# A change to a kernel

A Trainium2 kernel in Tile. Each change is traced through the code before it is run; then its result is given, and at the end why.

## The inputs

From the reference program:

~~~python
D_MODEL = 1024
BATCH = 1
SEQ = 256
DEPTH = 1
DEC_BATCH = 1
DEC_SEQ = 1024
PAST_LEN = 512
GRID_W = 64
MIX_WIDTH = D_MODEL
H_A = 4
DK_A = MIX_WIDTH // 8
DV_A = MIX_WIDTH // 8
H_B = 4
D_HEAD_B = MIX_WIDTH // 16
D_FF = ((8 * D_MODEL // 3 + 127) // 128) * 128
HGRN_CHUNK = 32
Q_BLOCK = 128
ROPE_THETA = 10000.0
N_MOD = 9
EPS = 1e-6
kernel_name = "hymba_hgrn2_diffattn_macaron_dit_step"
_drawn_inputs = setup_inputs
def setup_inputs(seed: int = 0) -> dict:
    key = jax.random.key(seed)
    ks = jax.random.split(key, 24)
    f32 = jnp.float32
    def nrm(k, shape, s=1.0):
        return s * jax.random.normal(k, shape, f32)
    mix_in = 3 * H_A * DK_A + 2 * H_A * DV_A + 3 * H_B * 2 * D_HEAD_B
    mix_out = H_A * DV_A + H_B * 2 * D_HEAD_B
    return {
        "x_prompt": nrm(ks[0], (BATCH, SEQ, D_MODEL)),
        "x_sample": nrm(ks[1], (DEC_BATCH, DEC_SEQ, D_MODEL)),
        "c": nrm(ks[2], (DEC_BATCH, D_MODEL)),
        "cache_attn_k": nrm(ks[3], (DEC_BATCH, DEPTH, PAST_LEN, H_B, 2, D_HEAD_B)),
        "cache_attn_v": nrm(ks[4], (DEC_BATCH, DEPTH, PAST_LEN, H_B, 2 * D_HEAD_B), 0.5),
        "state_hgrn": nrm(ks[5], (DEC_BATCH, DEPTH, 2, H_A, DK_A, DV_A), 0.5),
        "c_ctx": nrm(ks[6], (D_MODEL,)),
        "w_ada": nrm(ks[7], (DEPTH, D_MODEL, N_MOD * D_MODEL), 0.5 * D_MODEL ** -0.5),
        "b_ada": nrm(ks[8], (DEPTH, N_MOD * D_MODEL), 0.02),
        "norm_ffn1": 1.0 + nrm(ks[9], (DEPTH, D_MODEL), 0.05),
        "w_ffn1_in": nrm(ks[10], (DEPTH, D_MODEL, 2 * D_FF), D_MODEL ** -0.5),
        "w_ffn1_out": nrm(ks[11], (DEPTH, D_FF, D_MODEL), D_FF ** -0.5),
        "norm_mix": 1.0 + nrm(ks[12], (DEPTH, D_MODEL), 0.05),
        "w_mix_in": nrm(ks[13], (DEPTH, D_MODEL, mix_in), D_MODEL ** -0.5),
        "w_mix_out": nrm(ks[14], (DEPTH, mix_out, D_MODEL), mix_out ** -0.5),
        "hgrn_lb_logits": nrm(ks[15], (DEPTH + 1, H_A * DK_A), 0.5),
        "hgrn_out_norm": 1.0 + nrm(ks[16], (DEPTH, DV_A), 0.05),
        "attn_q_norm": 1.0 + nrm(ks[17], (DEPTH, D_HEAD_B), 0.05),
        "attn_k_norm": 1.0 + nrm(ks[18], (DEPTH, D_HEAD_B), 0.05),
        "attn_lambda": nrm(ks[19], (DEPTH, 4, D_HEAD_B), 0.1),
        "attn_subln": 1.0 + nrm(ks[20], (DEPTH, 2 * D_HEAD_B), 0.05),
        "norm_ffn2": 1.0 + nrm(ks[21], (DEPTH, D_MODEL), 0.05),
        "w_ffn2_in": nrm(ks[22], (DEPTH, D_MODEL, 2 * D_FF), D_MODEL ** -0.5),
        "w_ffn2_out": nrm(ks[23], (DEPTH, D_FF, D_MODEL), D_FF ** -0.5),
    }
def setup_inputs(seed=0):
    import zlib
    import numpy as np
    out = dict(_drawn_inputs(seed))
    spreads = {}
    factors = {'cache_attn_k': 5.979,
     'cache_attn_v': 4.99,
     'state_hgrn': 8.0,
     'norm_ffn1': 7.363,
     'hgrn_out_norm': 7.363,
     'attn_q_norm': 8.0,
     'attn_lambda': 8.0,
     'attn_subln': 5.978,
     'norm_ffn2': 7.132}
    for name, (base, spread) in spreads.items():
        noise = np.random.default_rng([zlib.crc32(name.encode()), seed]).standard_normal(out[name].shape)
        drawn = base * np.exp(spread * noise) if base else spread * noise
        out[name] = __import__('jax').numpy.asarray(drawn.astype(out[name].dtype))
    for name, factor in factors.items():
        out[name] = (out[name] * factor).astype(out[name].dtype)
    return out
~~~

## The kernel

This version passes the check below. Parts that the changes do not touch are left out, as marked.

~~~python
from collections import deque
from contextlib import ExitStack
import numpy as np
import concourse.bass as bass
import concourse.tile as tile
from concourse import mybir
F32 = mybir.dt.float32
F32R = mybir.dt.float32r
U8 = mybir.dt.uint8
AF = mybir.ActivationFunctionType
ALU = mybir.AluOpType
AX = mybir.AxisListType
PSUM = bass.MemoryType.PSUM
DRAM = bass.MemoryType.DRAM
P = 128
D = 1024
KD = D // P
NS, NP, NC = 1024, 256, 512
NT = NS + NP
TT = NT // P
FF = 2816
NF = FF // P
EPS = 1e-6
LAM_INIT = 0.2
CH = [(0, 512), (512, 512), (1024, 256)]
COND = [0, 0, 1]
FGROUPS = [(f, f + 1) for f in range(0, NF, 2)]
def sub(a, off, dims):
    return bass.AP(tensor=a.tensor, offset=a.offset + off,
                   ap=[list(a.ap[0])] + [list(d) for d in dims])
class Engine:
    def __init__(self, tc, eng):
        self.tc, self.eng, self.pinned = tc, eng, False
    def __getattr__(self, name):
        f = getattr(self.eng, name)
        def call(*a, **k):
            r = f(*a, **k)
            if self.pinned and r is not None:
                self.tc.keep_in_program_order(r)
            return r
        return call
class Engines:
    def __init__(self, tc):
        for n in ("tensor", "vector", "scalar", "gpsimd", "sync"):
            setattr(self, n, Engine(tc, getattr(tc.nc, n)))
    def pin(self, *names):
        for n in ("tensor", "vector", "scalar", "gpsimd", "sync"):
            getattr(self, n).pinned = n in names
class Kern:
    def __init__(self, tc, ins, outs):
        self.tc, self.nc, self.i, self.o = tc, Engines(tc), ins, outs
        self.wq, self.wready, self.side = deque(), deque(), []
        self.h, self.hgen = [None] * 3, [None] * 3
    def pool(self, name, space=None, side=None):
        kw = {} if space is None else {"space": space}
        if space != DRAM:
            kw["reuse_waits"] = "tile"
        if side is not None:
            kw["side"] = side
        return self.tc.tile_pool(name=name, bufs=1, **kw)
    def bank(self, name, cols=512, ps=None):
        pool, bufs = ps or self.ps
        t = pool.tile([P, 512], F32, tag="b", bufs=bufs, name=name)
        return t[:, :cols]
    def wload(self):
        nc = self.nc
        src, name = self.wq.popleft()
        shape = list(src.shape)
        raw = self.wp.tile(shape, F32, tag="wr", bufs=2, name=name + "r")
        nc.sync.dma_start(raw, src)
        hi = self.wp.tile(shape, F32R, tag="wh", bufs=4, name=name + "h")
        nc.scalar.copy(hi, raw)
        lo = self.wp.tile(shape, F32R, tag="wl", bufs=4, name=name + "l")
        nc.gpsimd.tensor_tensor(lo, raw, hi.bitcast(F32), op=ALU.subtract)
        self.wready.append((hi, lo))
    def ahead(self, n):
        while len(self.wready) < n and self.wq:
            self.wload()
    def wpop(self):
        self.ahead(1)
        return self.wready.popleft()
    def wcols(self, w, k0, nk, col, m, name):
        self.wq.append((w[0, k0 * P:(k0 + nk) * P, col:col + m].rearrange("(k p) m -> p k m", p=P), name))
    def tick(self):
        for g in list(self.side):
            if next(g, self) is self:
                self.side.remove(g)
    def finish(self, g):
        if g in self.side:
            for _ in g:
                pass
            self.side.remove(g)
    def finish_all(self):
        while self.side:
            self.tick()
    def mm3(self, out, pairs):
        nc = self.nc
        n = len(pairs)
        for j, (sh, sl, mh, ml) in enumerate(pairs):
            nc.tensor.matmul(out, sh, mh, start=j == 0, stop=False)
            nc.tensor.matmul(out, sh, ml, start=False, stop=False)
            nc.tensor.matmul(out, sl, mh, start=False, stop=j == n - 1)
    def setup(self, cp, tp):
        nc, i = self.nc, self.i
        cc = tp.tile([16, P], F32, tag="cc", bufs=1, name="cc")
        nc.scalar.dma_start(cc[0:8, :], i["c"].rearrange("o (r c) -> (o r) c", c=P))
        nc.scalar.dma_start(cc[8:16, :], i["c_ctx"].rearrange("(r c) -> r c", c=P))
        self.ident = cp.tile([P, P], F32, name="ident")
        nc.sync.dma_start(self.ident, i["c_ident"])
        self.ones = cp.tile([P, P], F32, name="ones")
        nc.gpsimd.memset(self.ones, 1.0)
        self.nh = cp.tile([P, 8], F32, name="nh")
        nc.gpsimd.memset(self.nh, -0.5)
        vec = tp.tile([104, P], F32, tag="vec", bufs=1, name="vec")
# ... lines 115 to 118 left out
        cs = tp.tile([16, P], F32, tag="cs", bufs=1, name="cs")
# ... lines 120 to 122 left out
        self.cst = cp.tile([P, KD, 2, 16], F32, name="cst")
# ... lines 124 to 127 left out
        self.vt = cp.tile([P, 104], F32, name="vt")
        nc.vector.tensor_copy(self.vt, pv)
        dl = cp.tile([P, 4], F32, name="dl")
        nc.vector.tensor_tensor(dl, self.vt[:, 96:100], self.vt[:, 100:104], op=ALU.subtract)
        tau = cp.tile([P, 4], F32, name="tau")
        nc.scalar.activation(tau, dl, AF.Tanh, scale=0.5)
        self.c0 = cp.tile([P, 4], F32, name="c0")
        nc.vector.tensor_scalar(self.c0, tau, 0.25, 0.75, op0=ALU.mult, op1=ALU.add)
        self.c1 = cp.tile([P, 4], F32, name="c1")
        nc.vector.tensor_scalar(self.c1, tau, -0.25, 0.25, op0=ALU.mult, op1=ALU.add)
        self.c1n = cp.tile([P, 4], F32, name="c1n")
        nc.vector.tensor_scalar(self.c1n, tau, 0.25, -0.25, op0=ALU.mult, op1=ALU.add)
        self.mt = [cp.tile([P, KD, 2], F32, name=f"mt{j}") for j in range(9)]
        self.sv = {}
        self.cp = cp
    def ada(self, tp, j, bufs):
        nc, i = self.nc, self.i
        ws = []
        def load(k):
            w = tp.tile([P, D], F32, tag="wada", bufs=bufs, name=f"wada{j}_{k}")
            nc.sync.dma_start(w, i["w_ada"][0, k * P:(k + 1) * P, j * D:(j + 1) * D])
            ws.append(w)
# ... lines 150 to 160 left out
        m = tp.tile([P, 256], F32, tag="wada", bufs=bufs, name=f"mada{j}")
# ... lines 162 to 169 left out
        if j in (1, 4, 7):
            s = self.cp.tile([P, KD, 2], F32, name=f"sv{j}")
# ... lines 172 to 176 left out
    def ada_block(self, tp, hp, b):
        nc, i = self.nc, self.i
        if b == 2:
            w = [hp.tile([P, KD, 256], F32, tag=t, name=f"wadb{t}") for t in ("hh2", "hl2")]
        else:
            w = hp.tile([P, 2, KD, 256], F32, tag=("hl1", "hh1")[b % 2], name=f"wadb{b}")
# ... lines 183 to 195 left out
        m = tp.tile([P, P], F32, tag="mada", bufs=2, name=f"madb{b}")
# ... lines 197 to 202 left out
        if b == 0:
            self.sv[0] = self.cp.tile([P, KD, 2], F32, name="sv1")
# ... lines 205 to 207 left out
    def load_x(self, c, rows):
        o, n = CH[c]
        self.rows[c] = rows
        for t, r in enumerate(rows):
            src = self.i["x_sample"][0][o + t * P:o + (t + 1) * P, :] if c < 2 else \
                self.i["x_prompt"][0][t * P:(t + 1) * P, :]
            self.nc.sync.dma_start(r, src)
    def x_sq(self, tp, c):
        ms = self.ms[c] = self.cp.tile([P, 2, 4], F32, name=f"ms{c}")
        for t, r in enumerate(self.rows[c]):
            for h in range(2):
                sq = tp.tile([P, 512], F32, tag="t", bufs=7, name=f"sqin{c}_{t}_{h}")
                self.nc.scalar.activation(sq, r[:, h * 512:(h + 1) * 512], AF.Square, accum_out=ms[:, h, t:t + 1])
    def x_T(self, xp, c):
        nc = self.nc
        n = CH[c][1]
        xt = self.x[c] = xp.tile([P, KD, n], F32, tag=f"x{c}", name=f"x{c}")
        for d in range(KD):
            b = self.bank(f"xt{c}_{d}", n)
            for t, r in enumerate(self.rows[c]):
                nc.tensor.transpose(b[:, t * P:(t + 1) * P], r[:, d * P:(d + 1) * P], self.ident)
            if d % 2 or c == 1:
                nc.vector.tensor_copy(xt[:, d], b)
            else:
                nc.scalar.copy(xt[:, d], b)
    def sumsq(self, tp, c, d):
        nc = self.nc
        n = CH[c][1]
        h = d // 4
        if d % 4 == 0:
            acc = tp.tile([P, n], F32, tag="t", bufs=7, name=f"sacc{c}_{h}")
            nc.scalar.activation(acc, self.x[c][:, d], AF.Square)
            self.acc[c] = [acc] if h == 0 else self.acc[c] + [acc]
        else:
            sq = tp.tile([P, n], F32, tag="t", bufs=7, name=f"sq{c}_{d}")
            nc.scalar.activation(sq, self.x[c][:, d], AF.Square)
            (nc.vector if h else nc.gpsimd).tensor_tensor(self.acc[c][h], self.acc[c][h], sq, op=ALU.add)
    def norm(self, tp, hp, c, which, ms=None, spill=None, step=4, lag=2):
# ... lines 246 to 259 left out
        m = tp.tile([P, 4], F32, tag="nm", bufs=2, name=f"nm{which}_{c}")
        nc.vector.tensor_scalar(m[:, :nt], ms[:, :nt], 1.0 / D, EPS, op0=ALU.mult, op1=ALU.add)
        r = tp.tile([P, 4], F32, tag="nr", bufs=2, name=f"nr{which}_{c}")
        nc.gpsimd.tensor_tensor(r[:, :nt], m[:, :nt], self.nh[:, :nt], op=ALU.pow)
        dg = tp.tile([P, nt, P], F32, tag="t", bufs=7, name=f"ndg{which}_{c}")
# ... lines 265 to 269 left out
        rb = self.bank(f"rb{which}_{c}", n)
        nc.tensor.matmul(rb, self.ones, dg.rearrange("p a b -> p (a b)"), start=True, stop=True)
        hi = hp.tile([P, KD, n], F32R, tag=f"hh{c}", name=f"hh{which}_{c}")
        lo = hp.tile([P, KD, n], F32R, tag=f"hl{c}", name=f"hl{which}_{c}")
        self.h[c] = hi, lo
        if not which:
            yield
        s, sh = self.sv[which], self.mt[3 * which]
        cd = COND[c]
        for d in range(KD):
            t = tp.tile([P, n], F32, tag="t", bufs=7, name=f"nt{which}_{c}_{d}")
            nc.vector.tensor_tensor(t, self.x[c][:, d], rb, op=ALU.mult)
            nc.scalar.activation(t, t, AF.Identity, scale=s[:, d, cd:cd + 1], bias=sh[:, d, cd:cd + 1])
            if d % 2:
                nc.vector.tensor_copy(hi[:, d], t)
                nc.vector.tensor_tensor(lo[:, d], t, hi[:, d].bitcast(F32), op=ALU.subtract)
            else:
                nc.scalar.copy(hi[:, d], t)
                nc.gpsimd.tensor_tensor(lo[:, d], t, hi[:, d].bitcast(F32), op=ALU.subtract)
            if d % step == step - 1 and d < KD - 1:
                yield
        if spill is not None:
            nc.sync.dma_start(spill[c], self.x[c])
    def start_norm(self, c, g):
        self.hgen[c] = g
        self.side.append(g)
    def need(self, c):
        if self.hgen[c] is not None:
            self.finish(self.hgen[c])
            self.hgen[c] = None
        return self.h[c]
    def ffn_units(self, win, wout, name):
        for fs in FGROUPS:
            for f in fs:
                self.wcols(win, 0, KD, f * P, P, f"{name}g{f}")
                self.wcols(win, 0, KD, FF + f * P, P, f"{name}u{f}")
            for f in fs:
                self.wq.append((wout[0, f * P:(f + 1) * P, :], f"{name}o{f}"))
    def ffn(self, tp, gp, g, name, done):
        nc = self.nc
        gt = {}
        def part_in(f, c, wg, wu):
# ... lines 312 to 315 left out
            s = tp.tile([P, n], F32, tag="t", bufs=7, name=f"{name}s{f}_{c}")
# ... lines 317 to 320 left out
            v = tp.tile([P, n], F32, tag="t", bufs=7, name=f"{name}v{f}_{c}")
            nc.vector.tensor_tensor(v, s, pu, op=ALU.mult)
            gh = gp.tile([P, n], F32R, tag=f"gh{f % 2}_{c}", name=f"{name}gh{f}_{c}")
            nc.scalar.copy(gh, v)
            gl = gp.tile([P, n], F32R, tag=f"gl{f % 2}_{c}", name=f"{name}gl{f}_{c}")
# ... lines 326 to 328 left out
        def part_out(fs, c, wo, last):
            n = CH[c][1]
            for d in range(KD):
                po = self.bank(f"{name}po{fs[0]}_{c}_{d}", n)
                ds = slice(d * P, (d + 1) * P)
                self.mm3(po, [(w[0][:, ds], w[1][:, ds], gt[f, c][0], gt[f, c][1]) for f, w in zip(fs, wo)])
                xx = self.x[c][:, d]
                nc.vector.scalar_tensor_tensor(xx, po, g[:, d, COND[c]:COND[c] + 1], xx, op0=ALU.mult, op1=ALU.add)
                if last:
                    done(c, d)
                if d % (2 if last else 4) == 1:
                    self.tick()
        for fs in FGROUPS[:-1]:
# ... lines 342 to 348 left out
            for c in range(3):
                part_out(fs, c, wo, False)
                if c == 0:
                    self.ahead(2)
# ... lines 353 to 361 left out
        wo = [self.wpop() for f in fs]
        part_out(fs, 0, wo, True)
        for c in range(1, 3):
            part_in(fs[1], c, wg, wu)
        self.ahead(2)
        for c in range(1, 3):
            part_out(fs, c, wo, True)
    def scratch(self, dp):
        self.v_d = dp.tile([P, TT, 512], F32, name="v_d")
        self.gs_d = dp.tile([P, TT, 512], F32, name="gs_d")
        self.va_d = dp.tile([P, TT, 512], F32, name="va_d")
        self.q_d = [dp.tile([P, 4, NT], F32, name=f"q_d{j}") for j in range(2)]
        self.k_d = [dp.tile([P, 4, 512 + NT], F32, name=f"k_d{j}") for j in range(2)]
        self.mo_d = [dp.tile([P, KD, NT], F32, name=f"mo_d{j}") for j in range(2)]
    def mix_consts(self, mp):
        nc, i = self.nc, self.i
        mf = self.apj.tile([P, 7, 64], F32, tag="qy", bufs=3, name="mf")
        nc.sync.dma_start(mf, i["c_mask"])
        self.mask0 = mp.tile([P, 64], F32, name="mask0")
        nc.vector.tensor_copy(self.mask0, mf[:, 0])
        self.mask = mp.tile([P, 6, 64], U8, name="mask")
        nc.vector.tensor_copy(self.mask, mf[:, 1:7])
        self.gam = mp.tile([P, P], F32, name="gam")
        nc.sync.dma_start(self.gam, i["hgrn_out_norm"][0].partition_broadcast(P))
        self.qg = mp.tile([P, 64], F32, name="qg")
        nc.sync.dma_start(self.qg, i["attn_q_norm"][0].partition_broadcast(P))
        nc.vector.tensor_scalar(self.qg, self.qg, -0.125, None, op0=ALU.mult)
        self.kg = mp.tile([P, 64], F32, name="kg")
        nc.sync.dma_start(self.kg, i["attn_k_norm"][0].partition_broadcast(P))
    def load_rope(self, mp, isk):
        self.rope = mp.tile([P, 2, 8, 64], F32, tag="rope", bufs=1, name=f"rope{isk}")
        self.nc.sync.dma_start(self.rope, self.i["c_rope"])
        r3 = self.rope.rearrange("p a t e -> p (a t) e")
        self.nc.gpsimd.tensor_tensor(r3, r3, sub(self.kg if isk else self.qg, 0, [(0, 16), (1, 64)]), op=ALU.mult)
    def tok_units(self, col, name):
        for kh in range(2):
            self.wcols(self.i["w_mix_in"], 4 * kh, 4, col, 256, f"{name}w{kh}")
    def proj_tok(self, name, emit):
        w = [self.wpop(), self.wpop()]
        for pr in range(TT // 2):
            for _ in self.proj_pair(w, name, emit, pr):
                self.tick()
            if pr == 0:
                self.ahead(2)
    def proj_pair(self, w, name, emit, pr):
        b = self.bank(f"{name}b{pr}")
        for j in range(2):
            t = 2 * pr + j
            hh, hl = self.need(t // 4)
            sl = slice(t % 4 * P, (t % 4 + 1) * P)
            self.mm3(b[:, j * 256:(j + 1) * 256],
                     [(hh[:, k, sl], hl[:, k, sl], w[k // 4][0][:, k % 4], w[k // 4][1][:, k % 4])
# ... lines 414 to 420 left out
    def proj_T(self, name, emit):
        w = self.wpop()
        for c, (o, n) in enumerate(CH):
            hh, hl = self.need(c)
            b = self.bank(f"{name}b{c}", n)
            self.mm3(b, [(w[0][:, k], w[1][:, k], hh[:, k], hl[:, k]) for k in range(KD)])
            emit(c, o, n, b)
            self.tick()
            if c == 0:
                self.ahead(3)
    def proj_v(self, ap, hp):
        nc = self.nc
        def emit(pr, b):
            st = ap.tile([P, 2, 256], F32, tag="s2", bufs=3, name=f"hv{hp}_{pr}")
            nc.scalar.copy(st.rearrange("p a b -> p (a b)"), b)
            nc.sync.dma_start(self.v_d[:, 2 * pr:2 * pr + 2, hp * 256:(hp + 1) * 256], st)
        self.proj_tok(f"hi{hp}", emit)
    def proj_g(self, ap, hp):
        nc = self.nc
        def emit(pr, b):
            st = ap.tile([P, 2, 256], F32, tag="s2", bufs=3, name=f"hg{hp}_{pr}")
            f = st.rearrange("p a b -> p (a b)")
            nc.scalar.activation(f, b, AF.Silu)
            nc.gpsimd.tensor_tensor(f.rearrange("p (a b) -> p a b", a=4), f.rearrange("p (a b) -> p a b", a=4),
                                    sub(self.gam, 0, [(0, 4), (1, P)]), op=ALU.mult)
            nc.sync.dma_start(self.gs_d[:, 2 * pr:2 * pr + 2, hp * 256:(hp + 1) * 256], st)
        self.proj_tok(f"hg{hp}", emit)
    def proj_av(self, ap, g):
        nc = self.nc
        def emit(pr, b):
            st = ap.tile([P, 2, 256], F32, tag="s2", bufs=3, name=f"av{g}_{pr}")
            nc.scalar.copy(st.rearrange("p a b -> p (a b)"), b)
            nc.sync.dma_start(self.va_d[:, 2 * pr:2 * pr + 2, g * 256:(g + 1) * 256], st)
            if pr == 4:
                nc.sync.dma_start(self.o["new_attn_v"][0, 0].rearrange("(t p) h e -> p t (h e)", p=P)
                                  [:, :, g * 256:(g + 1) * 256], st)
        return f"av{g}", emit
    def qk_T(self, ap, y, dst, g, col, name):
        nc = self.nc
# ... lines 460 to 464 left out
        hi = ap.tile([P, 512], F32R, tag="hl", bufs=4, name=name + "hi")
        nc.scalar.copy(hi, b)
        lo = ap.tile([P, 512], F32R, tag="hl", bufs=4, name=name + "lo")
        nc.vector.tensor_tensor(lo, b, hi.bitcast(F32), op=ALU.subtract)
        for s, d in ((hi, dst[0]), (lo, dst[1])):
            nc.sync.dma_start(d[:, 2 * g:2 * g + 2, col:col + 256], s.bitcast(F32).rearrange("p (a b) -> p a b", a=2))
    def proj_qk(self, ap, g, isk):
# ... lines 472 to 474 left out
        def emit(pr, b):
            n = f"{nm}{g}_{pr}"
            b3 = b.rearrange("p (a b) -> p a b", a=8)
            sq = ap.tile([P, 512], F32, tag="s2", bufs=3, name=n + "sq")
            nc.scalar.activation(sq, b, AF.Square)
            m = ap.tile([P, 8], F32, tag="qm", bufs=2, name=n + "m")
            nc.vector.reduce_sum(m, sq.rearrange("p (a b) -> p a b", a=8), axis=AX.X)
            nc.vector.tensor_scalar(m, m, 1.0 / 64, EPS, op0=ALU.mult, op1=ALU.add)
            r = ap.tile([P, 8], F32, tag="qr", bufs=2, name=n + "r")
            nc.gpsimd.tensor_tensor(r, m, self.nh, op=ALU.pow)
            yield
            y = ap.tile([P, 512], F32, tag="qy", bufs=3, name=n + "y")
# ... lines 487 to 494 left out
            if pr < 4:
                t2 = ap.tile([P, 512], F32, tag="s2", bufs=3, name=n + "t")
# ... lines 497 to 507 left out
            if isk:
                self.qk_T(ap, y, self.k_d, g, 512 + 256 * pr, n)
            else:
                self.qk_T(ap, y, self.q_d, g, 256 * pr, n)
        return f"{nm}{g}", emit
    def cache_k(self, ap):
        nc = self.nc
        src = self.i["cache_attn_k"][0, 0].rearrange("(t p) h m e -> p t (h m e)", p=P)
        for g in range(2):
            for pr in range(2):
                y = ap.tile([P, 512], F32, tag="qy", bufs=3, name=f"ck{g}_{pr}")
                nc.sync.dma_start(y.rearrange("p (a b) -> p a b", a=2),
                                  src[:, 2 * pr:2 * pr + 2, g * 256:(g + 1) * 256])
                yield
                self.qk_T(ap, y, self.k_d, g, 256 * pr, f"ck{g}_{pr}")
    def hgrn_units(self, hd):
        for col, nm in ((hd * P, "wq"), (1024 + hd * P, "wf"), (1536 + hd * P, "wb")):
            self.wcols(self.i["w_mix_in"], 0, KD, col, P, f"h{hd}{nm}")
    def hgrn_q(self, gp, hd):
        q = gp.tile([P, NT], F32, tag="I", bufs=2, name=f"h{hd}q")
        self.proj_T(f"h{hd}wq", lambda c, o, n, b: self.nc.scalar.copy(q[:, o:o + n], b))
        return q
    def hgrn_in(self, ap, gp, hd, q):
        nc = self.nc
        n_ = f"h{hd}"
        A = gp.tile([P, 2, NT], F32, tag="A", name=n_ + "A")
        B = gp.tile([P, 2, NT], F32, tag="B", name=n_ + "B")
        pr = gp.tile([P, 2, NT], F32, tag="P1", name=n_ + "P1")
        def e_f(dr):
            def e(c, o, n, b):
                t = ap.tile([P, n], F32, tag="s2", bufs=3, name=f"{n_}t{dr}_{c}")
                nc.scalar.activation(t, b, AF.Tanh, scale=0.5)
                nc.vector.tensor_scalar(pr[:, dr, o:o + n], t, self.c1[:, hd:hd + 1], self.c0[:, hd:hd + 1],
                                        op0=ALU.mult, op1=ALU.add)
                nc.gpsimd.tensor_scalar(A[:, dr, o:o + n], t, self.c1n[:, hd:hd + 1], self.c1[:, hd:hd + 1],
                                        op0=ALU.mult, op1=ALU.add)
                nc.vector.tensor_tensor(B[:, 1 - dr, o:o + n], q[:, o:o + n], pr[:, dr, o:o + n], op=ALU.mult)
            return e
        self.proj_T(n_ + "wf", e_f(0))
        self.proj_T(n_ + "wb", e_f(1))
        return A, B, q, pr
    def hgrn(self, ap, gp, hd, arrs):
        nc = self.nc
        A, B, q, pr = arrs
        n_ = f"h{hd}"
        groups = [(0, 4), (4, 8), (8, 10)]
        sc = gp.tile([P, TT, P], F32, tag="sc", name=n_ + "sc")
        s64 = gp.tile([P, TT, 64], F32, tag="v", name=n_ + "s64")
        I = gp.tile([P, NT], F32, tag="I", bufs=2, name=n_ + "I0")
# ... lines 557 to 559 left out
        def interleave(s):
            I = gp.tile([P, NT], F32, tag="I", bufs=2, name=f"{n_}I{s}")
            nc.scalar.copy(I.rearrange("p (c r j) -> p c r j", r=2, j=s),
                           sub(A, 0, [(2 * s, NT // (2 * s)), (NT + s, 2), (1, s)]))
            return I
        def pairs(I, lv, move):
            banks = []
            for a, e in ((0, 8), (8, 10)):
                b = self.bank(f"{n_}s{lv}_{a}", (e - a) * 64)
                for t in range(a, e):
                    for h in range(2):
                        nc.tensor.matmul(b[64 * h:64 * h + 64, (t - a) * 64:(t - a + 1) * 64],
                                         I[:, t * P + 64 * h:t * P + 64 * h + 64], move(t * P, h), start=True, stop=True,
                                         tile_position=(0, 64 * h))
                banks.append((a, e, b.rearrange("p (a b) -> p a b", b=64)))
            return banks
        for a, e, b in pairs(I, "d", lambda o, h: q[:, o + 64 * h:o + 64 * h + 64]):
            nc.vector.tensor_tensor(s64[:, a:e], b, sub(self.mask0, 0, [(0, e - a), (1, 64)]), op=ALU.mult)
        I = interleave(1)
        st = ap.tile([P, 2, P], F32, tag="st", bufs=1, name=n_ + "st")
# ... lines 580 to 582 left out
        for lv in range(7):
            nb = NT // s
            C = nb // 2
# ... lines 586 to 591 left out
            if lv < 6:
                I = interleave(2 * s)
# ... lines 594 to 596 left out
            for a, e, b in banks:
                if lv < 6:
                    nc.vector.copy_predicated(s64[:, a:e], self.mask[:, lv].unsqueeze(1).to_broadcast([P, e - a, 64]), b)
                else:
                    for h in range(2):
                        r = slice(64 * h, 64 * h + 64)
                        nc.scalar.copy(sc[r, a:e, 64 - 64 * h:128 - 64 * h], b[r])
            if lv == 6:
                for h in range(2):
                    r = slice(64 * h, 64 * h + 64)
                    nc.scalar.copy(sc[r, :, 64 * h:64 * h + 64], s64[r])
            p2 = gp.tile([P, nb], F32, tag="P2" if lv % 2 == 0 else "P1", name=f"{n_}P{2 * s}")
# ... lines 609 to 613 left out
        v = gp.tile([P, TT, P], F32, tag="v", name=n_ + "v")
        nc.sync.dma_start(v, self.v_d[:, :, hd * P:(hd + 1) * P])
        yield
        S = gp.tile([P, 2, TT, P], F32, tag="P1", name=n_ + "S")
        fin = ap.tile([P, 2, P], F32, tag="fin", bufs=1, name=n_ + "fin")
        def kt_of(dr, a, e):
            b = self.bank(f"{n_}kt{dr}_{a}", (e - a) * P)
            for t in range(a, e):
                nc.tensor.transpose(b[:, (t - a) * P:(t - a + 1) * P], A[:, dr, t * P:(t + 1) * P], self.ident)
            kt = ap.tile([P, 4, P], F32, tag="hl", bufs=4, name=f"{n_}kt{dr}{a}")
            nc.scalar.copy(kt[:, :e - a].rearrange("p a b -> p (a b)"), b)
            return kt
        def chain(dr, a, e, kt):
            u = self.bank(f"{n_}u{dr}_{a}", (e - a) * P)
            ts = list(range(a, e))[::1 if dr == 0 else -1]
            for t in ts:
                nc.tensor.matmul(u[:, (t - a) * P:(t - a + 1) * P], kt[:, t - a], v[:, t], start=True, stop=True)
            for t in ts:
                ut = u[:, (t - a) * P:(t - a + 1) * P]
# ... lines 633 to 638 left out
                else:
                    src = st[:, dr] if (dr, t) in ((0, 0), (1, 7)) else S[:, dr, t]
                    nc.vector.scalar_tensor_tensor(dst, src, pr[:, dr * TT + t:dr * TT + t + 1], ut,
                                                   op0=ALU.mult, op1=ALU.add)
        order = [((0, 0, 4), (1, 4, 8)), ((0, 4, 8), (1, 0, 4)), ((0, 8, 10), (1, 8, 10))]
        kts = [kt_of(*x) for x in order[0]]
        yield
        for j, pair in enumerate(order):
            for x, kt in zip(pair, kts):
                chain(*x, kt)
            if j < 2:
                kts = [kt_of(*x) for x in order[j + 1]]
            yield
        for dr in range(2):
            nc.sync.dma_start(self.o["new_state"][0, 0, dr, hd], fin[:, dr])
        prev = None
        for a, e in groups:
            w = (e - a) * P
            gs = ap.tile([P, 4, P], F32, tag="s2", bufs=3, name=f"{n_}gs{a}")[:, :e - a]
            nc.sync.dma_start(gs, self.gs_d[:, a:e, hd * P:(hd + 1) * P])
            b = self.bank(f"{n_}o{a}", w)
            for t in range(a, e):
                o = b[:, (t - a) * P:(t - a + 1) * P]
                ops = [(sc[:, t], v[:, t])]
                if t != 8:
                    ops.append((B[:, 1, t * P:(t + 1) * P], st[:, 0] if t == 0 else S[:, 0, t]))
                if t != 9:
                    ops.append((B[:, 0, t * P:(t + 1) * P], st[:, 1] if t == 7 else S[:, 1, t]))
                for j, (l, r) in enumerate(ops):
                    nc.tensor.matmul(o, l, r, start=j == 0, stop=j == len(ops) - 1)
            b3 = b.rearrange("p (a b) -> p a b", b=P)
            y = ap.tile([P, 4, P], F32, tag="s2", bufs=3, name=f"{n_}y{a}")[:, :e - a]
            nc.scalar.activation(y, b3, AF.Square)
            m = ap.tile([P, 4], F32, tag="hm", bufs=2, name=f"{n_}m{a}")[:, :e - a]
            nc.vector.reduce_sum(m, y, axis=AX.X)
            nc.vector.tensor_scalar(m, m, 1.0 / P, EPS, op0=ALU.mult, op1=ALU.add)
            r = ap.tile([P, 4], F32, tag="hr", bufs=2, name=f"{n_}r{a}")[:, :e - a]
            nc.gpsimd.tensor_tensor(r, m, self.nh[:, :e - a], op=ALU.pow)
            nc.vector.tensor_tensor(y, b3, sub(r, 0, [(1, e - a), (0, P)]), op=ALU.mult)
            nc.gpsimd.tensor_tensor(y, y, gs, op=ALU.mult)
            yield
            if prev is not None:
                self.mo_T(ap, *prev)
            prev = (y, hd, a, e, f"{n_}mo{a}")
            yield
        yield
        yield
        self.mo_T(ap, *prev)
    def mo_T(self, ap, y, kt, a, e, name, ps=None):
        nc = self.nc
        w = (e - a) * P
        b = self.bank(name, w, ps)
        for t in range(e - a):
            nc.tensor.transpose(b[:, t * P:(t + 1) * P], y[:, t], self.ident)
        hi = ap.tile([P, 512], F32R, tag="hl", bufs=4, name=name + "hi")[:, :w]
        nc.scalar.copy(hi, b)
        lo = ap.tile([P, 512], F32R, tag="hl", bufs=4, name=name + "lo")[:, :w]
        nc.vector.tensor_tensor(lo, b, hi.bitcast(F32), op=ALU.subtract)
        nc.sync.dma_start(self.mo_d[0][:, kt, a * P:e * P], hi.bitcast(F32))
        nc.sync.dma_start(self.mo_d[1][:, kt, a * P:e * P], lo.bitcast(F32))
    def att_consts(self, cp, tp):
        nc, i = self.nc, self.i
        self.sg = cp.tile([P, P], F32, name="sg")
        nc.sync.dma_start(self.sg, i["attn_subln"][0].partition_broadcast(P))
        nc.vector.tensor_scalar(self.sg, self.sg, 1.0 - LAM_INIT, None, op0=ALU.mult)
        l4 = tp.tile([P, 4, 64], F32, tag="l4", name="l4")
        nc.sync.dma_start(l4.rearrange("p a b -> p (a b)"),
                          i["attn_lambda"][0].rearrange("a b -> (a b)").partition_broadcast(P))
        lp = tp.tile([P, 2, 64], F32, tag="lp", name="lp")
        nc.vector.tensor_tensor(lp, l4[:, 0:4:2], l4[:, 1:4:2], op=ALU.mult)
        ls = tp.tile([P, 2], F32, tag="ls", name="ls")
        nc.vector.reduce_sum(ls, lp, axis=AX.X)
        nc.scalar.activation(ls, ls, AF.Exp)
        self.nlam = cp.tile([P, 1], F32, name="nlam")
        nc.vector.tensor_tensor(self.nlam, ls[:, 1:2], ls[:, 0:1], op=ALU.subtract)
        nc.vector.tensor_scalar(self.nlam, self.nlam, -LAM_INIT, None, op0=ALU.add)
    def att_load(self, hp, hd):
        nc = self.nc
        n_ = f"a{hd}"
        NK = 512 + NT
        z = hd % 2
        qq = hp.tile([P, 2, NT], F32R, tag=f"hh{z}", name=f"{n_}q")
        kk = hp.tile([P, 2, NK], F32R, tag=f"hl{z}", name=f"{n_}k")
        kl = hp.tile([P, NK], F32R, tag=("hh2", "hl2")[z], name=f"{n_}kl")
        qs, k1 = [qq[:, 0], qq[:, 1]], [kk[:, 0], kk[:, 1]]
        for m in range(2):
            a = slice(64 * m, 64 * m + 64)
            for r in range(2):
                nc.sync.dma_start(qs[m][64 * r:64 * r + 64].bitcast(F32), self.q_d[(m + r) % 2][a, hd])
                nc.sync.dma_start(k1[m][64 * r:64 * r + 64].bitcast(F32), self.k_d[0][a, hd])
            if m == 0:
                nc.sync.dma_start(kl.bitcast(F32), self.k_d[1][:, hd])
        return qs, k1, kl
    def att_load_v(self, kp, hd):
        nc = self.nc
        v = kp.tile([P, 14, P], F32, tag="av", bufs=2, name=f"a{hd}v")
        nc.sync.dma_start(v[:, 0:4], self.i["cache_attn_v"][0, 0].rearrange("(t p) h e -> p t h e", p=P)[:, :, hd])
        nc.sync.dma_start(v[:, 4:14], self.va_d[:, :, hd * P:(hd + 1) * P])
        return v,
    def attention(self, hp, ap, tp, psS, first, at_last, rest):
        loaded = {0: first}
        pipe, tails = deque(), []
        def step():
            for g in list(tails):
                if next(g, self) is self:
                    tails.remove(g)
        def tail(args):
            g = self.att_tail(tp, *args)
            next(g)
            tails.append(g)
        def acc(hd, a):
            return (tp.tile([P, 4, P], F32, tag="o4", bufs=3, name=f"a{hd}o4{a}"),
                    tp.tile([P, 4], F32, tag="s0", bufs=3, name=f"a{hd}s0{a}"),
                    tp.tile([P, 4], F32, tag="q0", bufs=3, name=f"a{hd}q0{a}"))
        def back():
            blk, t, args = pipe.popleft()
            next(blk)
            if t in (3, 7):
                tail(args)
        small = None
        for hd in range(4):
            for t in range(8):
                if t == 2:
                    if hd < 3:
                        loaded[hd + 1] = self.att_load(hp, hd + 1) + self.att_load_v(ap, hd + 1)
                    else:
                        at_last()
                    small_acc = acc(hd, 8)
                    small = self.att_prompt(ap, psS, hd, loaded[hd], *small_acc)
                if t % 4 == 0:
                    full_acc = acc(hd, t)
                blk = self.att_block(ap, psS, hd, t, loaded[hd], *full_acc)
                old = pipe[0][0] if len(pipe) == 2 else None
                next(blk)
                if old:
                    next(old)
                    next(old)
                elif rest:
                    next(rest.pop(0))
                next(blk)
                next(blk)
                if old:
                    next(old)
                elif rest:
                    next(rest.pop(0))
                next(blk)
                if pipe:
                    next(pipe[-1][0])
                if old:
                    back()
                if small is not None and next(small, self) is self:
                    small = None
                    tail((hd, 8, 10) + small_acc)
                step()
                pipe.append((blk, t, (hd, t // 4 * 4, t + 1) + full_acc))
        next(pipe[-1][0])
        while pipe:
            for _ in range(3):
                next(pipe[0][0])
            back()
        return tails
    def att_sq(self, ap, o, q, name):
        j = ap.tile([P, P], F32, tag="osq", bufs=2, name=name + "osq")
        self.nc.scalar.activation(j, o, AF.Square, accum_out=q)
    def att_prompt(self, ap, psS, hd, loaded, o2, s0, q0):
        nc = self.nc
        qs, k1, kl, v = loaded
        n_ = f"a{hd}p"
        S = psS.tile([P, 1536], F32, tag="S", bufs=2, name=f"{n_}S")
        ks = slice(1536, 1792)
        for m in range(2):
            r = slice(64 * m, 64 * m + 64)
            for j in range(2):
                out = S[:, (2 * m + j) * 256:(2 * m + j + 1) * 256]
                t = slice((8 + j) * P, (9 + j) * P)
                nc.tensor.matmul(out, qs[m][:, t], k1[m][:, ks], start=True, stop=False)
                nc.tensor.matmul(out, qs[m][r, t], kl[r, ks], start=False, stop=True)
        mx = ap.tile([P, 4], F32, tag="pmx", bufs=1, name=f"{n_}mx")
        nc.vector.tensor_reduce(mx, S[:, 0:1024].rearrange("p (a b) -> p a b", a=4), axis=AX.X, op=ALU.min)
        p = ap.tile([P, 4, 256], F32, tag="pp", bufs=1, name=f"{n_}p")
        s1 = ap.tile([P, 2], F32, tag="ps1", bufs=1, name=f"{n_}s1")
        for m in range(2):
            for j in range(2):
                n = 2 * m + j
                nc.scalar.activation(p[:, n], S[:, n * 256:(n + 1) * 256], AF.Exp, bias=mx[:, n:n + 1], scale=-1.0,
                                     accum_out=(s1 if m else s0)[:, j:j + 1])
        yield
        r1 = ap.tile([P, 2], F32, tag="pr1", bufs=1, name=f"{n_}r1")
        nc.vector.reciprocal(r1, s1)
        cf = ap.tile([P, 2], F32, tag="pcf", bufs=1, name=f"{n_}cf")
        nc.vector.scalar_tensor_tensor(cf, s0[:, 0:2], self.nlam, r1, op0=ALU.mult, op1=ALU.mult)
        for j in range(2):
            nc.vector.scalar_tensor_tensor(p[:, j], p[:, 2 + j], cf[:, j:j + 1], p[:, j], op0=ALU.mult, op1=ALU.add)
        yield
        b = self.bank(f"{n_}T", 512, self.psb)
        for n in range(4):
            nc.tensor.transpose(b[:, n * P:(n + 1) * P], p[:, n // 2, n % 2 * P:(n % 2 + 1) * P], self.ident)
        aT = ap.tile([P, 4, P], F32, tag="paT", bufs=1, name=f"{n_}aT")
        nc.scalar.copy(aT.rearrange("p a b -> p (a b)"), b)
        yield
        o = self.bank(f"{n_}o", 2 * P, self.psb)
        for j in range(2):
            for n in range(2):
                nc.tensor.matmul(o[:, j * P:(j + 1) * P], aT[:, 2 * j + n], v[:, 12 + n], start=n == 0, stop=n == 1)
        nc.vector.tensor_copy(o2[:, 0:2].rearrange("p a b -> p (a b)"), o)
        for j in range(2):
            self.att_sq(ap, o2[:, j], q0[:, j:j + 1], f"{n_}{j}")
    def att_tail(self, ap, hd, a, e, o4, s0, q0):
        nc = self.nc
        n_ = f"a{hd}"
        ne = e - a
        o4, s0, q0 = o4[:, :ne], s0[:, :ne], q0[:, :ne]
        y = ap.tile([P, 4, P], F32, tag="ay", bufs=2, name=f"{n_}y{a}")[:, :ne]
        m = ap.tile([P, 4], F32, tag="am", bufs=2, name=f"{n_}m{a}")[:, :ne]
        r0 = ap.tile([P, 4], F32, tag="ar0", bufs=2, name=f"{n_}r0{a}")[:, :ne]
        nc.vector.reciprocal(r0, s0)
        nc.gpsimd.tensor_tensor(m, q0, r0, op=ALU.mult)
        nc.gpsimd.tensor_tensor(m, m, r0, op=ALU.mult)
        nc.gpsimd.tensor_scalar(m, m, 1.0 / P, EPS, op0=ALU.mult, op1=ALU.add)
        r = ap.tile([P, 4], F32, tag="ar", bufs=2, name=f"{n_}r{a}")[:, :ne]
        nc.gpsimd.tensor_tensor(r, m, self.nh[:, :ne], op=ALU.pow)
        nc.gpsimd.tensor_tensor(r, r, r0, op=ALU.mult)
        nc.gpsimd.tensor_tensor(y, o4, sub(r, 0, [(1, ne), (0, P)]), op=ALU.mult)
        nc.gpsimd.tensor_tensor(y, y, sub(self.sg, 0, [(0, ne), (1, P)]), op=ALU.mult)
        yield
        yield
        yield
        self.mo_T(ap, y, 4 + hd, a, e, f"{n_}mo{a}", self.psb)
    def att_block(self, ap, psS, hd, t, loaded, o4, s0, q0):
        nc = self.nc
        qs, k1, kl, v = loaded
        n_ = f"a{hd}_{t}"
        sl = t % 4
        nk, kc = 1536, 512
        nt = nk // P
        ps, ss, Ss = [], [], []
        def scores(m):
            S = psS.tile([P, 1536], F32, tag="S", bufs=2, name=f"{n_}S{m}")
            for c in range(nk // kc):
                out = S[:, c * kc:(c + 1) * kc]
                ks = slice(c * kc, (c + 1) * kc)
                r = slice(64 * m, 64 * m + 64)
                nc.tensor.matmul(out, qs[m][:, t * P:(t + 1) * P], k1[m][:, ks], start=True, stop=False)
                nc.tensor.matmul(out, qs[m][r, t * P:(t + 1) * P], kl[r, ks], start=False, stop=True)
            Ss.append(S)
        def soft(m):
            S = Ss[m]
            mx = ap.tile([P, 1], F32, tag="mx", bufs=4, name=f"{n_}mx{m}")
            nc.vector.tensor_reduce(mx, S[:, :nk], axis=AX.X, op=ALU.min)
            p = ap.tile([P, 1536], F32, tag=f"p{m}", bufs=3 - m, name=f"{n_}p{m}")[:, :nk]
            s = s0[:, sl:sl + 1] if m == 0 else ap.tile([P, 1], F32, tag="s1", bufs=2, name=f"{n_}s1")
            nc.scalar.activation(p, S[:, :nk], AF.Exp, bias=mx, scale=-1.0, accum_out=s)
            ps.append(p)
            ss.append(s)
        scores(0)
        yield
        soft(0)
        yield
        scores(1)
        yield
        soft(1)
        yield
        r1 = ap.tile([P, 1], F32, tag="r1", bufs=2, name=f"{n_}r1")
        nc.vector.reciprocal(r1, ss[1])
        cf = ap.tile([P, 1], F32, tag="cf", bufs=2, name=f"{n_}cf")
        nc.vector.scalar_tensor_tensor(cf, ss[0], self.nlam, r1, op0=ALU.mult, op1=ALU.mult)
        nc.vector.scalar_tensor_tensor(ps[0], ps[1], cf, ps[0], op0=ALU.mult, op1=ALU.add)
        yield
        aT = ap.tile([P, 12, P], F32, tag="aT", bufs=1, name=f"{n_}aT")
        for j in range(0, 12, 4):
            w = min(4, nt - j)
            if w > 0:
                b = self.bank(f"{n_}T{j}", w * P, self.psb)
                for q in range(w):
                    nc.tensor.transpose(b[:, q * P:(q + 1) * P], ps[0][:, (j + q) * P:(j + q + 1) * P], self.ident)
                nc.scalar.copy(aT[:, j:j + w].rearrange("p a b -> p (a b)"), b)
            yield
        o = self.bank(f"{n_}o", P, self.psb)
        for j in range(nt):
            nc.tensor.matmul(o, aT[:, j], v[:, j], start=j == 0, stop=j == nt - 1)
        nc.vector.tensor_copy(o4[:, sl], o)
        self.att_sq(ap, o4[:, sl], q0[:, sl:sl + 1], n_)
        yield
    def load_mo(self, hp, c, a, e):
        nc = self.nc
        o, n = CH[c]
        if c not in self.mo:
            self.mo[c] = [hp.tile([P, KD, n], F32R, tag=f"{tg}{c}", name=f"mo{tg}{c}") for tg in ("hh", "hl")]
        for j in range(2):
            nc.sync.dma_start(self.mo[c][j][:, a:e].bitcast(F32), self.mo_d[j][:, a:e, o:o + n])
    def load_x2(self, xp, c):
        self.x[c] = xp.tile([P, KD, CH[c][1]], F32, tag=f"x{c}", name=f"xr{c}")
        for d in range(0, KD, 4):
            self.nc.sync.dma_start(self.x[c][:, d:d + 4], self.xd[c][:, d:d + 4])
            yield
    def loads(self, hp, xp):
        for c in range(1, 3):
            for k in range(0, KD, 2):
                self.load_mo(hp, c, k, k + 2)
                if k % 4:
                    yield
            yield from self.load_x2(xp, c)
    def mix_out(self, c, ds, done):
        nc = self.nc
        n = CH[c][1]
        mo = self.mo[c]
        for d in ds:
            w = self.wpop()
            b = self.bank(f"mob{c}_{d}", n)
            self.mm3(b, [(w[0][:, k], w[1][:, k], mo[0][:, k], mo[1][:, k]) for k in range(KD)])
            xx = self.x[c][:, d]
            nc.vector.scalar_tensor_tensor(xx, b, self.mt[5][:, d, COND[c]:COND[c] + 1], xx,
                                           op0=ALU.mult, op1=ALU.add)
            done(c, d)
            self.ahead(3)
            self.tick()
    def out_y(self, tp, c, hf):
        nc = self.nc
        o, n = CH[c]
        dst = self.o["y_sample"][0] if c < 2 else self.o["y_prompt"][0]
        o = o if c < 2 else 0
        yield
        for t in range(n // P):
            r = tp.tile([P, 512], F32, tag="t", bufs=7, name=f"yo{c}_{t}_{hf}")
            b = self.bank(f"yb{c}_{t}_{hf}")
            for q in range(4):
                nc.tensor.transpose(b[:, q * P:(q + 1) * P], self.x[c][:, hf * 4 + q, t * P:(t + 1) * P], self.ident)
            if t % 2:
# ... lines 967 to 972 left out
def build(tc, ins, outs):
    K = Kern(tc, ins, outs)
# ... lines 975 to 977 left out
    MIX = [["g0", "k0"], ["v1", "k1"], ["g1", "q0"], ["q1", "a0", "a1"]]
    COL = {"v": 512, "g": 2048, "q": 2560, "k": 3072, "a": 3584}
    K.tok_units(512, "hi0")
    for hd in range(4):
# ... lines 982 to 988 left out
    with ExitStack() as top:
        cp = top.enter_context(K.pool("cp"))
        K.wp = top.enter_context(K.pool("wp"))
        dp = top.enter_context(K.pool("dp", DRAM))
        K.scratch(dp)
        K.xd = [dp.tile([P, KD, n], F32, name=f"xd{c}") for c, (o, n) in enumerate(CH)]
# ... lines 995 to 997 left out
        with K.pool("xx", side="right") as xp, K.pool("t1", side="right") as t1:
            with K.pool("t0", side="right") as t0:
                K.setup(cp, t0)
                blocks = [K.ada_block(t0, hp, b) for b in range(4)]
                K.load_x(0, [t0.tile([P, D], F32, tag="xin", bufs=4, name=f"xin0_{t}") for t in range(4)])
# ... lines 1003 to 1009 left out
                for b in range(4):
# ... lines 1011 to 1014 left out
                    elif b == 1:
                        K.ahead(2)
                        rows = [hp.tile([P, 2, D], F32, tag=t, name="x1" + t) for t in ("hh2", "hl2")]
                        K.load_x(1, [r[:, j] for r in rows for j in range(2)])
                    next(norm, None)
            with K.pool("g", side="right") as gp, K.pool("t2", side="right") as t2:
                K.load_x(2, [t2.tile([P, D], F32, tag="wada", bufs=2, name=f"xin2_{t}") for t in range(2)])
# ... lines 1022 to 1043 left out
                def done1(c, d):
                    K.sumsq(t1, c, d)
                    if d == KD - 1:
                        K.start_norm(c, K.norm(t1, hp, c, 1, spill=K.xd, lag=(1,4,2)[c]))
# ... lines 1048 to 1059 left out
        for hd in range(4):
# ... lines 1061 to 1066 left out
            for w in MIX[hd]:
                g = int(w[1])
                if w == "g0":
                    K.load_rope(mp, True)
                elif w == "g1":
                    K.load_rope(mp, False)
                if w[0] == "v":
                    K.proj_v(ap, g)
                elif w[0] == "g":
                    K.proj_g(ap, g)
                elif w[0] == "k":
                    K.proj_tok(*K.proj_qk(ap, g, True))
                elif w[0] == "q":
                    K.proj_tok(*K.proj_qk(ap, g, False))
                elif w == "a0":
                    avs = [[K.wpop(), K.wpop(), *K.proj_av(ap, g)] for g in range(2)]
                    def av(g, prs):
                        for pr in prs:
                            for _ in K.proj_pair(avs[g][:2], *avs[g][2:], pr):
                                K.tick()
# ... lines 1087 to 1107 left out
            def done2(c, d):
                K.sumsq(t1, c, d)
                if d == KD - 1:
                    K.start_norm(c, K.norm(t1, hp, c, 2, lag=(2, 2, 1)[c]))
# ... lines 1112 to 1124 left out
                    def done3(c, d):
                        if d % 4 == 3:
                            K.side.append(K.out_y(t1, c, d // 4))
                    K.ffn(t1, gp, K.mt[8], "f2", done3)
                    K.finish_all()
def constants():
# ... lines 1131 to 1137 left out
    inv = np.power(np.float32(10000.0), -np.arange(0, 32, 2, dtype=np.float32) / np.float32(32)).astype(np.float32)
    tok = np.arange(NS)
    row = (tok // 64).astype(np.float32)[:, None] * inv
    col = (tok % 64).astype(np.float32)[:, None] * inv
    cos = np.concatenate([np.cos(row)] * 2 + [np.cos(col)] * 2, axis=1)
    sin = np.concatenate([np.sin(row), -np.sin(row), np.sin(col), -np.sin(col)], axis=1)
    rope = np.stack([cos, sin]).astype(np.float32).reshape(2, 8, P, 64).transpose(2, 0, 1, 3)
    return {"c_ident": np.eye(P, dtype=np.float32), "c_mask": mask, "c_rope": np.ascontiguousarray(rope)}
_INS = ["x_prompt", "x_sample", "c", "cache_attn_k", "cache_attn_v", "state_hgrn", "c_ctx", "w_ada", "b_ada",
        "norm_ffn1", "w_ffn1_in", "w_ffn1_out", "norm_mix", "w_mix_in", "w_mix_out", "hgrn_lb_logits",
        "hgrn_out_norm", "attn_q_norm", "attn_k_norm", "attn_lambda", "attn_subln", "norm_ffn2",
        "w_ffn2_in", "w_ffn2_out"]
_OUTS = {"y_prompt": (1, NP, D), "y_sample": (1, NS, D), "new_attn_k": (1, 1, NP, 4, 2, 64),
         "new_attn_v": (1, 1, NP, 4, P), "new_state": (1, 1, 2, 4, P, P)}
def kernel(**inputs):
    import concourse.bacc as bacc
    from concourse.bass_utils import run_bass_kernel_spmd
    nc = bacc.Bacc("TRN2", target_bir_lowering=False, num_devices=1)
    arrays = {k: np.ascontiguousarray(inputs[k]) for k in _INS}
    arrays.update(constants())
    ins = {k: nc.dram_tensor(k, a.shape, mybir.dt.from_np(a.dtype), kind="ExternalInput").ap()
           for k, a in arrays.items()}
    outs = {k: nc.dram_tensor(k, s, F32, kind="ExternalOutput").ap() for k, s in _OUTS.items()}
    with tile.TileContext(nc) as tc:
        build(tc, ins, outs)
    r = run_bass_kernel_spmd(nc, [arrays], core_ids=[0])
    return tuple(r.results[0][k] for k in _OUTS)
~~~

## The check

Each version is built for the chip and then run in the instruction-level simulator with its race detector on. The run must end, and the outputs must be finite and agree with the reference within bounds. A version can fail by a data race, a semaphore race, a deadlock, NaN or inf, wrong values, a read of memory that it has not written, or a refusal by the build. The simulator fills memory that was never written with NaN and refuses most reads of bytes that still belong to an earlier tile. Tile gives a tile its slot at its first write; tiles of one tag take their slots in the order in which the code first writes them, while other ready work may be reordered; a deadlock over slots is found when the kernel is built. The race detector takes semaphore waits and drains, with what follows from them, as order. Queue order serves between TensorE's matmuls and transposes, except in the row-tile case below; on another engine it does not order a compute instruction's write after an earlier compute instruction's read, whatever the distance. It also counts as data races, when nothing orders them, two engines on one PSUM bank and 32-partition quadrant, reads included; two matmuls from different row tiles of one tiling mode into one bank and quadrant; and two Pool instructions in which different Q7 cores both read or both write the same 16 partitions, the cores being counted from each operand's start partition. A wait on an engine's compute instruction covers its earlier compute instructions. Most reads of SBUF or PSUM bytes last written under another tensor's name are refused, padding included.

## Change 1, to the kernel above

~~~diff
--- before.py
+++ after.py
@@ -720,15 +720,18 @@
         qq = hp.tile([P, 2, NT], F32R, tag=f"hh{z}", name=f"{n_}q")
         kk = hp.tile([P, 2, NK], F32R, tag=f"hl{z}", name=f"{n_}k")
         kl = hp.tile([P, NK], F32R, tag=("hh2", "hl2")[z], name=f"{n_}kl")
+        qe = self.wp.tile([P, NS], F32R, tag="wl", bufs=4, name=f"{n_}qe")
         qs, k1 = [qq[:, 0], qq[:, 1]], [kk[:, 0], kk[:, 1]]
         for m in range(2):
             a = slice(64 * m, 64 * m + 64)
             for r in range(2):
                 nc.sync.dma_start(qs[m][64 * r:64 * r + 64].bitcast(F32), self.q_d[(m + r) % 2][a, hd])
                 nc.sync.dma_start(k1[m][64 * r:64 * r + 64].bitcast(F32), self.k_d[0][a, hd])
-            if m == 0:
-                nc.sync.dma_start(kl.bitcast(F32), self.k_d[1][:, hd])
-        return qs, k1, kl
+                nc.sync.dma_start(kl[64 * r:64 * r + 64, m * 768:(m + 1) * 768].bitcast(F32),
+                                  self.k_d[1][a, hd, r * 768:(r + 1) * 768])
+            nc.sync.dma_start(qe[64 - 64 * m:128 - 64 * m].bitcast(F32), self.q_d[0][a, hd, 0:NS])
+        nc.sync.dma_start(kl[:, 1536:NK].bitcast(F32), self.k_d[1][:, hd, 1536:NK])
+        return qs, k1, kl, qe
     def att_load_v(self, kp, hd):
         nc = self.nc
         v = kp.tile([P, 14, P], F32, tag="av", bufs=2, name=f"a{hd}v")
@@ -802,7 +805,7 @@
         self.nc.scalar.activation(j, o, AF.Square, accum_out=q)
     def att_prompt(self, ap, psS, hd, loaded, o2, s0, q0):
         nc = self.nc
-        qs, k1, kl, v = loaded
+        qs, k1, kl, _, v = loaded
         n_ = f"a{hd}p"
         S = psS.tile([P, 1536], F32, tag="S", bufs=2, name=f"{n_}S")
         ks = slice(1536, 1792)
@@ -866,20 +869,21 @@
         self.mo_T(ap, y, 4 + hd, a, e, f"{n_}mo{a}", self.psb)
     def att_block(self, ap, psS, hd, t, loaded, o4, s0, q0):
         nc = self.nc
-        qs, k1, kl, v = loaded
+        qs, k1, kl, qe, v = loaded
         n_ = f"a{hd}_{t}"
         sl = t % 4
-        nk, kc = 1536, 512
+        nk = 1536
         nt = nk // P
         ps, ss, Ss = [], [], []
         def scores(m):
             S = psS.tile([P, 1536], F32, tag="S", bufs=2, name=f"{n_}S{m}")
-            for c in range(nk // kc):
-                out = S[:, c * kc:(c + 1) * kc]
-                ks = slice(c * kc, (c + 1) * kc)
-                r = slice(64 * m, 64 * m + 64)
-                nc.tensor.matmul(out, qs[m][:, t * P:(t + 1) * P], k1[m][:, ks], start=True, stop=False)
-                nc.tensor.matmul(out, qs[m][r, t * P:(t + 1) * P], kl[r, ks], start=False, stop=True)
+            q = slice(t * P, (t + 1) * P)
+            for c in range(0, nk, 512):
+                nc.tensor.matmul(S[:, c:c + 512], qs[m][:, q], k1[m][:, c:c + 512], start=True, stop=False)
+            for r, c, n in ((0, 0, 512), (1, 768, 256), (1, 1024, 512), (0, 512, 256)):
+                rs = slice(64 * r, 64 * r + 64)
+                o = m * 768 + c - 768 * r
+                nc.tensor.matmul(S[:, c:c + n], (qs[m] if r == m else qe)[rs, q], kl[rs, o:o + n], start=False, stop=c != 768)
             Ss.append(S)
         def soft(m):
             S = Ss[m]
~~~

### Trace

1. The diff, hunk by hunk.
- `att_load`: adds `qe` [128, 1024] F32R in pool `wp`, tag `wl`, bufs 4. The single `kl` load becomes four DMAs of [64, 768] and one of [128, 256]. Two DMAs fill `qe` by partition halves. The return gains `qe`.
- `att_prompt`: unpacks five items and ignores `qe`.
- `att_block`: unpacks `qe`, drops `kc`. `scores(m)` now issues three K=128 matmuls with `start=True`, then four K=64 matmuls on partitions 0:64 or 64:128 into the three banks of `S` (tag `S`, bufs 2).

2. Tuple shape. `loaded[hd + 1] = self.att_load(...) + self.att_load_v(...)` gives four items plus `v,`, five in all. Both unpackings take five. The lines that form `first` are left out.

3. Contents of `qs`. `qs[m][64r:64r+64]` comes from `q_d[(m + r) % 2][a, hd]`; `qk_T` stores `hi` to `dst[0]` and `lo` to `dst[1]`.
- m=0: rows 0:64 hi, rows 64:128 lo, of map 0.
- m=1: rows 0:64 lo, rows 64:128 hi, of map 1.
So rows `64m:64m+64` of `qs[m]` hold q hi. `k1[m]` holds k hi of map m in both halves, so the K=128 matmul gives (hi + lo)·k hi.

4. Contents of `qe`. `qe[64 - 64 * m:128 - 64 * m]` takes `q_d[0][a, hd, 0:NS]`. For m=0, rows 64:128 get q hi of map 0; for m=1, rows 0:64 get q hi of map 1. All 128 rows and 1024 columns are written. The read is `qe[rs, q]` when r != m: m=0, r=1 reads rows 64:128, map 0; m=1, r=0 reads rows 0:64, map 1. With t up to 7, `q` ends at 1024. Both reads find the right map.

5. Contents of `kl`. Rows `64r:64r+64`, columns `m*768:(m+1)*768` hold k lo of map m for keys `r*768:(r+1)*768`. The four DMAs cover columns 0:1536 on both halves. Columns 1536:1792 keep the old layout, with rows `64m` for map m, which is what `att_prompt` reads as `kl[r, ks]`. No byte is left unwritten.

6. The index `o = m * 768 + c - 768 * r`, by hand.
- m=0: (0,0,512) reads columns 0:512, keys 0:512. (1,768,256) reads 0:256 on rows 64:128, keys 768:1024. (1,1024,512) reads 256:768, keys 1024:1536. (0,512,256) reads 512:768, keys 512:768.
- m=1: the same offsets plus 768, namely 768:1280, 768:1024, 1024:1536, 1280:1536. The largest end is 1536.
Each output range `S[:, c:c + n]` matches its keys, and the four ranges tile 0:1536 once. The arithmetic equals the old one.

7. Accumulation bits. `S` is 6 KiB per partition, three banks: b0 columns 0:512, b1 512:1024, b2 1024:1536. Each bank gets one `start=True` matmul that writes all 512 columns on 128 partitions. The Trainium skill, page "PSUM — Partial Sum Buffer", says such a matmul clears only its own bank's bits and sets those of the columns it writes, and that the last-matmul flag has no effect on the bits. The four later matmuls therefore add. In b1, (1,768,256) carries `stop=False` and (0,512,256) carries `stop=True`, so the group closes once, on its last matmul. No output crosses a bank.

8. Operand legality. Stationary and moving operands both use `rs`, so they start on the same partition, 0 or 64, and both are F32R. The DMAs go through `.bitcast(F32)` from F32 DRAM tiles on the sync queue, so no cast is asked for. Contiguous runs are 768, 1024 or 256 elements. Nothing here is refusable.

9. Slots and space for `qe`. It takes 1024 × 4 = 4096 bytes per partition. Existing `wl` tiles are [128, 8, 128], [128, 4, 256] and [128, 1024], 4096 bytes each, so the tag does not grow. During attention at most two `qe` tiles are needed at once, head hd and head hd+1 from t=2, and `qe` of head hd−1 is last read at its t=7. Can prefetched weights hold the other slots? Tiles waiting in `wready` hold `wl` slots until their matmuls run. Counting only these, two or fewer waiting leave two slots; `self.ahead(3)` in `proj_T` can leave three. How many wait at attention entry, and what `at_last` loads, is decided in left-out lines of `build`. The printed lines show no cycle, and a slot deadlock stays only possible.

10. TensorE neighbours. The sequence per `scores(m)` is: full b0, full b1, full b2, then r0→b0, r1→b1 (768:1024), r1→b2, r0→b1 (512:768). In the old code each bank received one full matmul and one 64-row matmul from the single row tile `64m`; two different 64-row tiles never wrote the same bank of one `S`. Now b1 receives two K=64 matmuls: one from rows 64:128, one from rows 0:64. Both have M=128 and write all four quadrants. These are different row tiles of one tiling mode in one bank and quadrant.

11. Does anything order those two? The columns are disjoint, but the same PSUM page quotes that different row tiles cannot access one bank at the same time and that software must synchronise them. The Trainium skill, page "TensorE: Matmul & The Clock Gate", says matmuls start and end in program order but those on distinct row groups run concurrently, so queue order does not keep them apart. The check states likewise that queue order does not serve across row tiles. Between the two lies only r1→b2, a matmul of the same mode with no wait. Tile gives two TensorE instructions queue order only. Could an operand wait close it? The last matmul waits on the DMA of `kl[0:64]`, already needed by r0→b0, and no DMA depends on the r1→b1 matmul. No drain and no semaphore wait on that matmul is printed. The pair is unordered, from hd=0, t=0, m=0 onward.

12. Remaining places. r0→b0 followed by r1→b1 are different banks. r1→b1 and r1→b2 share a row tile. In `att_prompt`, m=0 writes columns 0:512 (b0) and m=1 writes 512:1024 (b1), one row tile per bank. The removed `kl` load carried only its own DMA dependency, which the new DMAs replace as tracked writes to the same tile. `soft(m)` reads `S` after all writes through Tile's cross-engine wait.

13. Weighing. Values, coverage and operands check out in steps 3 to 8. A slot deadlock on `wl` would be met first, at build, but it rests on left-out lines and is only possible. The two 64-row matmuls into bank b1 of `S` occur in every `scores` call on every schedule. The forecast is a data race, a PSUM bank conflict between `S[:, 768:1024]` from rows 64:128 and `S[:, 512:768]` from rows 0:64, in the first attention block.

Verdict before the run: it fails with a data race (chance of passing: 27 in 100).

### Result

The version failed with a data race.

~~~text
PsumBankConflict: PSUM bank conflict (core 0): PE WRITE(a0_0S0_13689) and the earlier PE WRITE(a0_0S0_13689) both use PSUM bank 3, partitions 0-31, and nothing orders them: the earlier instruction is PE instruction #9451 and engine PE is only synchronized with PE instructions through #9433. PSUM collision: two Tensor Engine matmuls from different row tiles (stationary operands at SBUF partitions 64 and 0, tiling mode 64x128) write the same PSUM bank quadrant (partitions 0-127 and 0-127) without ordering. The PE array runs different row tiles of one tiling mode concurrently; on trn2 this is NRT error 1004 (PSUM_COLLISION) at 4 or more fp32 columns per matmul and silently wrong sums at 1-2 columns.
Prior Instruction I-13694 :  PE Matmult wait:S[DMAHW3_49]>=704 out=[dt.float32@a0_0S0_13689_set+768:[[1536, 128], [1, 256]]] in=[dt.float32r@a0kl_13546_set+114688:[[1792, 64], [1, 256]], dt.float32r@a0qe_13547_set+65536:[[1024, 64], [1, 128]]] start_tensor_calc=False stop_tensor_calc=False tile_size=(64, 128) tile_position=(64, 0) 
Current Instruction I-13696 :  PE Matmult out=[dt.float32@a0_0S0_13689_set+512:[[1536, 128], [1, 256]]] in=[dt.float32r@a0kl_13546_set+512:[[1792, 64], [1, 256]], dt.float32r@a0q_13544_set:[[2560, 64], [1, 128]]] start_tensor_calc=False stop_tensor_calc=True tile_size=(64, 128) tile_position=(0, 0)  update:S[PE_49]+=7
~~~

## Trying a fix

Steps 10 and 11 found it. The message's two matmuls into bank 3 of `a0_0S0` are the entries `(1, 768, 256)` from partition 64 (`a0qe`, `+768`, I-13694) and `(0, 512, 256)` from partition 0 (`a0q`, `+512`, I-13696). PE is synchronized only through #9433, before #9451.

~~~diff
--- before.py
+++ after.py
@@ -728,6 +728,7 @@
                 nc.sync.dma_start(qs[m][64 * r:64 * r + 64].bitcast(F32), self.q_d[(m + r) % 2][a, hd])
                 nc.sync.dma_start(k1[m][64 * r:64 * r + 64].bitcast(F32), self.k_d[0][a, hd])
-                nc.sync.dma_start(kl[64 * r:64 * r + 64, m * 768:(m + 1) * 768].bitcast(F32),
-                                  self.k_d[1][a, hd, r * 768:(r + 1) * 768])
+                b, e = ((0, 512 * m + 512), (512 * m + 512, 1536))[r]
+                o = 512 * (m - r)
+                nc.sync.dma_start(kl[64 * r:64 * r + 64, b + o:e + o].bitcast(F32), self.k_d[1][a, hd, b:e])
             nc.sync.dma_start(qe[64 - 64 * m:128 - 64 * m].bitcast(F32), self.q_d[0][a, hd, 0:NS])
         nc.sync.dma_start(kl[:, 1536:NK].bitcast(F32), self.k_d[1][:, hd, 1536:NK])
@@ -881,8 +882,8 @@
             for c in range(0, nk, 512):
                 nc.tensor.matmul(S[:, c:c + 512], qs[m][:, q], k1[m][:, c:c + 512], start=True, stop=False)
-            for r, c, n in ((0, 0, 512), (1, 768, 256), (1, 1024, 512), (0, 512, 256)):
+            for r, c in ((0, 0), (1, 1024), (1 - m, 512)):
                 rs = slice(64 * r, 64 * r + 64)
-                o = m * 768 + c - 768 * r
-                nc.tensor.matmul(S[:, c:c + n], (qs[m] if r == m else qe)[rs, q], kl[rs, o:o + n], start=False, stop=c != 768)
+                o = c + 512 * (m - r)
+                nc.tensor.matmul(S[:, c:c + 512], (qs[m] if r == m else qe)[rs, q], kl[rs, o:o + 512], start=False, stop=True)
             Ss.append(S)
         def soft(m):
~~~

Each bank of `S` now gets one correction matmul, from one row tile: the middle bank from rows 64:128 for map 0 and rows 0:64 for map 1. Each half of `kl` holds 512 plus 1024 keys, still 1536 columns, so both row tiles stay in use and no space is added. The first run passed the build, so a slot deadlock is unlikely. The main risks are a wrong offset, though all four ranges check by hand, and a later race hidden so far. Chance of passing: 90 in 100.

The patched version passed the check.

The pass confirms that the bank-edge layout gives right values and builds, with no race left in the check; the patched version was not run on a chip. The patch cures the fault: no wait is added, and each bank of an `att_block` `S` takes its 64-row matmul from one row tile. It gives up the even 768/768 split within a map; over both maps each half still holds 1536 keys. No other printed place needs it.

## Why change 1 failed

The rule, from the check and from the Trainium skill, page "PSUM — Partial Sum Buffer": different row tiles of one tiling mode may not write one bank and 32-partition quadrant at once unless software orders them, disjoint columns included. In the original `att_block`, each `S` took all its K=64 matmuls from the single tile `r = slice(64 * m, 64 * m + 64)`.

A chip could be harmed too if the two overlap in time: that page reports error 1004 at four or more fp32 columns per matmul, and these write 256.

The trace in hindsight. Steps 10 and 11 decided it, and they hold: they named the pair that the message prints, in the first block. Steps 2 and 9 rested on left-out lines of `build` and said so. The slot deadlock on `wl` raised in step 9 is settled: the failing version built and ran to attention, and the patched version leaves the `qe` allocation as it was. The contents of `qs` and `qe` in steps 3 and 4 are borne out by the pass, which keeps both. The offsets of step 6 and the first 1536 columns of `kl` in step 5 were replaced, so no run took their values to the end.

To carry over. When a change spreads matmuls of one tiling mode over different row tiles, such as K=64 matmuls on partitions 0:64 and 64:128, map each output to its 512-column fp32 PSUM bank and its 32-partition quadrants. Check that no bank and quadrant receives two row tiles without a wait or an explicit drain between them; disjoint columns and queue order do not protect them.
